# A change to a kernel

A Trainium2 kernel in raw Bass. Each change is traced through the code before it is run; then its result is given, and at the end why.

## The inputs

From the reference program:

~~~python
D_MODEL = 1024
BATCH = 1
SEQ = 512
DEPTH = 2
HEAD_DIM = 64
PLE_DIM = 256
GRID_W = 64
ROPE_THETA = 10000.0
RMS_EPS = 1e-6
D_FF = 2816
A_HEADS = 12
A_KV_HEADS = 4
A_GROUP = A_HEADS // A_KV_HEADS
A_RADIUS = 128
B_PAIRS = ((128, 1), (512, 4), (2048, 16))
B_SLOTS = 4
B_HEADS = B_SLOTS * len(B_PAIRS)
C_HEADS = D_MODEL // HEAD_DIM
NA_KH = 8
NA_KW = 16
A_Q = A_HEADS * HEAD_DIM
A_KV = A_KV_HEADS * HEAD_DIM
B_W = B_HEADS * HEAD_DIM
AB_IN = A_Q + 2 * A_KV + 3 * B_W
AB_OUT = A_Q + B_SLOTS * HEAD_DIM
C_IN = 3 * C_HEADS * HEAD_DIM
C_OUT = C_HEADS * HEAD_DIM
N_EVEN = (DEPTH + 1) // 2
N_ODD = DEPTH // 2
NEG_INF = -1e30
DEPTH_2 = 1
EPS = 1e-6
D_MIX = D_MODEL
HG_HEADS = 4
HG_DK = 128
HG_DV = 128
HG_WIDTH = HG_HEADS * HG_DV
HG_CHUNK = 64
NSA_HEADS = 8
NSA_KV_GROUPS = 2
NSA_HD = 64
NSA_WIDTH = NSA_HEADS * NSA_HD
NSA_KV = NSA_KV_GROUPS * NSA_HD
CMP_BLOCK = 32
CMP_STRIDE = 16
CMP_HIDDEN = 256
SEL_BLOCK = 64
N_SEL = 16
WINDOW = 512
Q_BLOCK = 128
TOP_K = 8
def setup_inputs(seed=0):
    out = dict(first_inputs(seed))
    for name, value in second_inputs(seed + 1).items():
        if name != "x":
            out[name + "_2"] = value
    return out
def setup_inputs(seed=0):
    import zlib
    import numpy as np
    out = dict(_drawn_inputs(seed))
    spreads = {}
    factors = {'sink_a': 56.32,
     'norm1_g_2': 2.969,
     'hg_norm_g_2': 16.467,
     'cmp_pos_k_2': 8.0,
     'cmp_b1_k_2': 60.97,
     'cmp_pos_v_2': 14.085,
     'cmp_b1_v_2': 64.0,
     'final_g_2': 7.93,
     'norm2_g_2': 4.7,
     'router_bias_2': 3.366}
    for name, (base, spread) in spreads.items():
        noise = np.random.default_rng([zlib.crc32(name.encode()), seed]).standard_normal(out[name].shape)
        drawn = base * np.exp(spread * noise) if base else spread * noise
        out[name] = __import__('jax').numpy.asarray(drawn.astype(out[name].dtype))
    for name, factor in factors.items():
        out[name] = (out[name] * factor).astype(out[name].dtype)
    return out
~~~

## The kernel

This version passes the check below. Parts that the changes do not touch are left out, as marked.

~~~python
from contextlib import ExitStack, contextmanager
import numpy as np
import concourse.bass as bass
from concourse import mybir
ALU = mybir.AluOpType
ACT = mybir.ActivationFunctionType
AX = mybir.AxisListType
F32 = mybir.dt.float32
F32R = mybir.dt.float32r
I32 = mybir.dt.int32
P = 128
T = 512
TT = T // P
D = 1024
KD = D // P
# ... lines 16 to 35 left out
NORMS = ["ffn1_0", "mix_0", "ffn2_0", "ple_0", "ffn1_1", "mix_1", "ffn2_1", "ple_1", "norm1", "first", "norm2"]
# ... lines 37 to 79 left out
        self.eng, self.sem, self.n, self.turn = eng, sem, 0, None
# ... lines 81 to 96 left out
def block_kernel(nc, dr, out, stop_at=None):
    with ExitStack() as ctx:
        def sb(name, n):
            return ctx.enter_context(nc.sbuf_tensor(name, [P, n], F32))
        def sem(name):
            return ctx.enter_context(nc.semaphore(name))
        def tiles(ap, n):
            return ap.rearrange("p (a n) -> p a n", n=n)
# ... lines 105 to 113 left out
        big = sb("big", 16384)
# ... lines 115 to 119 left out
        eye = sb("eye", P)
        ones = sb("ones", P)
        eps = sb("eps", 1)
        sq_buf = sb("sq_buf", 2 * T)
        sil_buf = sb("sil_buf", 2 * T)
        std = sb("std", T)
        rstd = sb("rstd", T)
        tmp_buf = sb("tmp_buf", 2 * T)
        acc = sb("acc", T)
# ... lines 129 to 131 left out
        ps_t = ctx.enter_context(nc.psum_tensor("ps", [P, 8 * T], F32))
        h, xn, mixed = tiles(h_buf[:, :], T), tiles(xn_buf[:, :], T), tiles(mixed_buf[:, :], T)
# ... lines 134 to 138 left out
        sq, sil, tmp = tiles(sq_buf[:, :], T), tiles(sil_buf[:, :], T), tiles(tmp_buf[:, :], T)
        ps = tiles(ps_t[:, :], T)
# ... lines 141 to 152 left out
        def col(name):
            a, n = COLS[name]
            return cols[:, a:a + n]
        x_in = [sem(f"x_in{s}") for s in range(2)]
        cols_in, consts_in = sem("cols_in"), sem("consts_in")
# ... lines 158 to 165 left out
        acc_ready = sem("acc_ready")
        sum_ready = sem("sum_ready")
        sq_ready = sem("sq_ready")
        sq_used = sem("sq_used")
        std_ready = sem("std_ready")
# ... lines 171 to 173 left out
        x_classed = sem("x_classed")
        sil_ready = sem("sil_ready")
        mul_ready = sem("mul_ready")
# ... lines 177 to 182 stand in the diff
        ada_in = [sem(f"ada_in{s}") for s in range(ADA_S)]
        dve_own = sem("dve_own")
        act_own = sem("act_own")
# ... lines 186 to 188 left out
        NORM_N = {n: k for k, n in enumerate(NORMS)}
        TILEWISE = ["ffn1_0", "ffn1_1", "norm1"]
# ... lines 191 to 196 stand in the diff
        NORM_H = {"ffn1_0": 0, "mix_0": 8, "ffn2_0": 16, "ple_0": 24, "ffn1_1": 32, "mix_1": 40, "ffn2_1": 48,
                  "ple_1": 56, "first": 64, "norm1": 72, "norm2": 80}
        XN_AT = {n: KD * k for k, n in enumerate(("norm1", "norm2"))}
        AFTER = {"ffn1_0": "mix_0", "ffn2_0": "ple_0", "ffn1_1": "mix_1", "ffn2_1": "ple_1"}
        GATED = {n: k for k, n in enumerate(("ple_0", "ple_1"))}
        SCALED = {n: k for k, n in enumerate(n for n in NORMS if n not in XN_AT and n != "first")}
        both_gains, eps_2 = small[:, 96:104], small[:, 104:105]
        SPREAD = {n: k for k, n in enumerate(("mix_0", "mix_1"))}
        HID_AT = {f"ffn{k + 1}_{l}": NF * (2 * l + k) for l in range(2) for k in range(2)}
        def plan_ab():
# ... lines 207 to 210 left out
            for p in range(6):
                for t in range(TT):
                    lo, hi = max(t - 1, 0), min(t + 2, TT)
                    n, a, b = (hi - lo) * P, (lo - t + 1) * P, 2 * (len(units) % 2)
                    units.append(dict(
# ... lines 216 to 221 left out
                        pair=p, t=t))
            for p in range(2):
                for t in range(TT):
                    tk = slice(t * P, t * P + P)
                    c0 = [[256 + (4 * g + 2 * p + hf) * HD for g in range(3)] for hf in range(2)]
                    units.append(dict(
# ... lines 228 to 235 left out
                        pair=6 + p, t=t))
            return units
        C_LO = [0, 64, 192, 256]
        def plan_c():
# ... lines 240 to 242 left out
            for p in range(8):
                for t in range(TT):
                    lo, b = C_LO[t], 2 * (len(units) % 2)
                    slot = len(units) // 2 % 3
                    units.append(dict(
# ... lines 248 to 254 left out
                        pair=p, t=t))
            return units
        R_HQ, R_HF, R_HG = 0, 4 * T, 8 * T
        R_NQ, R_NR, R_KCV, R_KSW = 12 * T, 16 * T, 20 * T, 22 * T
# ... lines 259 to 305 left out
        att = {n: sem(f"att_{n}") for n in ("mask_in", "qkv", "sc_ready", "sc_read", "exps", "probs", "pt_ready", "pts", "pv", "out",
                                            "c_ready", "c_less", "c_exp", "c_probs")}
        n_units, C_AT, turns_n = plan_n(), 3, 0
        for j, un in enumerate(n_units):
# ... lines 310 to 330 left out
        hg = {n: sem(f"hg_{n}") for n in ("mask_in", "sig", "ln", "diff", "e", "ql", "kl", "qk", "mul", "pv",
                                          "ex", "kx", "x_ps", "x_sb", "o_sq", "o_sum", "o_std", "o_out", "lbe")}
# ... lines 333 to 358 left out
        o_out = [sem(f"o_out{s}") for s in range(2)]
# ... lines 360 to 387 left out
        before, iota_t = mask[:, 0:P], mask[:, P:P + T]
# ... lines 389 to 413 left out
        def each_unit(eng, phase, part, work=None, lead=None, beside=0):
# ... lines 415 to 447 left out
        def _(sp):
# ... lines 449 to 497 left out
            for st in STAGES:
# ... lines 499 to 515 left out
                elif st == "mix_1":
                    def bias(n):
# ... lines 518 to 543 left out
                elif st == "moe":
# ... lines 545 to 557 left out
                    def load_raw(e, s, j):
                        src = dr["exp_dn" if j == 2 else "exp_gu"][bass.ds(e, 1), :, :].rearrange("a p n -> p (a n)")
# ... lines 560 to 611 left out
        def _(pe):
# ... lines 613 to 617 left out
            def turns(n):
                if n == 1:
                    yield 0
# ... lines 621 to 628 stand in the diff
                                         ).then_inc(sq_used, 1)
                else:
                    pe.wait_ge(acc_ready, SUM_N[name] + 1)
                    nc.tensor.matmul(ps[:, SUM_BANK[name], :], ones[:, :], acc[:, :], start=True, stop=True).then_inc(sum_ready, 1)
# ... lines 633 to 644 left out
            def dense(phase, operand):
# ... lines 646 to 669 left out
                else:
# ... lines 671 to 690 left out
                        last = product(1, wl, x_hi, k, stop=(k == KD - 1))
                    last.then_inc(units_done, 1)
                    if operand == "ffn1_0":
# ... lines 694 to 699 stand in the diff
                        wh, wl = tiles(w_hi[s], P), tiles(w_lo[s], P)
                        for k in range(KD):
                            last = three(ps[:, s, :], wh[:, k, :], wl[:, k, :], x_hi[:, k, :], x_lo[:, k, :],
                                         k == 0, k == KD - 1)
                        last.then_inc(units_done, 1)
            def token_major(phase):
                U = BASE[phase][0]
                for c, ch in enumerate(CHUNKS[phase]):
                    width, deep, first = ch["width"], ch["deep"], ch["first"]
# ... lines 709 to 715 stand in the diff
                        pe.wait_ge(x_classed, 2 * KD)
                    for n in range(ch["units"]):
                        s = (first + n) % 2
                        pe.wait_ge(parted, CUT[phase] + first + n + 1)
                        wh, wl = (tiles(w[s][:, 0:deep * width], width) for w in (w_hi, w_lo))
                        for t in range(TT):
                            tk = slice(t * P, t * P + P)
                            for kk in range(deep):
                                k = deep * n + kk
# ... lines 725 to 730 stand in the diff
                    pe.wait_ge(ada["used"], 8 * g + 16)
                    for m in range(4):
                        last = nc.tensor.matmul(ps[:, 3, 4 * g + m:4 * g + m + 1], ada_acc[:, j * T + m * P:j * T + m * P + P],
                                                ones[:, 0:1], start=True, stop=True)
# ... lines 735 to 799 left out
                            last = nc.tensor.matmul(ps[64 * hf:64 * hf + 64, 6 + un["pair"] % 2, un["t"] * P:un["t"] * P + P], v,
                                                    pt_part[j % 2][:, c * P:c * P + P], start=(c < 2), stop=(c >= nk - 2))
# ... lines 802 to 813 left out
            def gated():
                units = n_units
                pe.wait_ge(att["qkv"], 1)
                def turn(k, srcs):
                    if k >= 2:
                        pe.wait_ge(att["pts"], k - 1)
                    for c, src in enumerate(srcs):
                        last = nc.tensor.transpose(ps[:, 4 + k % 2, c * P:c * P + P], src, eye[:, :])
                    last.then_inc(att["pt_ready"], 1)
                for i in range(len(units) + 3):
                    if i < len(units):
                        for k, (b, n, q, kk) in enumerate(units[i]["mms"]):
                            if i > 0:
                                pe.wait_ge(att["sc_read"], 4 * i + k - 3)
                            nc.tensor.matmul(ps[:, b, 0:n], q, kk, start=True, stop=True).then_inc(att["sc_ready"], 1)
                    if i == 0:
                        pe.wait_ge(hg["o_std"], 4)
                        for un in units:
# ... lines 832 to 837 stand in the diff
                        pe.wait_ge(att["probs"], j + 1)
                        for m, k in enumerate(un["pieces"]):
                            turn(k, [n_s[j % 3][:, a:a + P] for _, a, _ in un["chunks"][4 * m:4 * m + 4]])
                        if j == C_AT:
                            pe.wait_ge(att["c_probs"], 1)
                            for hf in range(2):
                                turn(c_pieces[hf], [c_p[:, T * hf + p * P:T * hf + p * P + P] for p in range(4)])
                    if i >= 3:
                        j = i - 3
                        un = units[j]
                        pe.wait_ge(att["pts"], un["pieces"][-1] + 1)
# ... lines 849 to 855 stand in the diff
                        for c, (hf, _, v) in enumerate(un["chunks"]):
                            last = nc.tensor.matmul(ps[64 * hf:64 * hf + 64, b, un["t"] * P:un["t"] * P + P], v,
                                                    n_pt[j % 2][:, c * P:c * P + P], start=(un["first"] and c < 2), stop=False)
# ... lines 859 to 864 left out
                        last.then_inc(att["pv"], 1)
            def hgrn():
                q, kk = tiles(big[:, R_HQ:R_HF], T), tiles(big[:, R_HF:R_HG], T)
                v = tiles(big[:, R_VI:R_VSW], T)
                def values(i):
                    hd, lv = i // 8, i % 8
                    pe.wait_ge(hg["mul"], i + 1)
                    if lv == 0 and hd >= 2:
                        pe.wait_ge(hg["o_out"], hd - 1)
# ... lines 874 to 878 left out
                pe.wait_ge(evac_done, u("tok_2") + 2 + 8)
                for i in range(33):
                    hd, lv = i // 8, i % 8
                    if i < 32:
                        if lv < 7:
                            pe.wait_ge(hg["ql"], 7 * hd + lv + 1)
                            pe.wait_ge(hg["kl"], 7 * hd + lv + 1)
# ... lines 886 to 910 left out
                    if lv == 5:
                        pe.wait_ge(hg["x_sb"], hd + 1)
                        for n, (a, b) in enumerate(X_PAIRS):
                            nc.tensor.matmul(ps[:, 4 + hd % 2, b * P:b * P + P], v[:, a, hd * P:hd * P + P],
# ... lines 915 to 921 stand in the diff
                    pe.wait_ge(evac_done, U + 2)
                if n % 16 == 0:
# ... lines 924 to 951 left out
            def router():
                for k in range(KD):
                    pe.wait_ge(x_hi_ready, PART_AT["norm2"] + k + 1)
# ... lines 955 to 963 left out
            def token_major_h():
                pe.wait_ge(h_ready, H_AT["mix_2"])
                for t in range(TT):
                    if t >= 2:
                        pe.wait_ge(tab["xt_sb"], t - 1)
                    for k in range(KD):
                        last = nc.tensor.transpose(ps[:, 2 + 2 * (t % 2) + k // 4, (k % 4) * P:(k % 4) * P + P],
                                                   h[:, k, t * P:t * P + P], eye[:, :])
# ... lines 972 to 977 stand in the diff
                    if g == 1:
                        pe.wait_ge(tab["xt_sb"], 3)
                    for k in range(KD):
                        last = nc.tensor.matmul(ps[:, 2 * g + k // 4, (k % 4) * P:(k % 4) * P + P], ones[:, :],
# ... lines 982 to 1003 left out
            def turn_blocks():
                pe.wait_ge(tab["blocks"], 1)
                nc.tensor.matmul(ps[0:1, 7, 0:P], small[:, 460:461], eye[:, :], start=True, stop=True).then_inc(tab["blocks"], 1)
# ... lines 1007 to 1106 left out
            for st in STAGES:
# ... lines 1108 to 1124 left out
                elif st == "mix_0":
                    pe.wait_ge(consts_in, 48)
# ... lines 1127 to 1131 left out
                elif st == "mix_1":
                    dense("in_c", st)
                    spread_rstd(st)
                    token_major("v_c")
                    folded("c")
                    dense("out_c", "out_c")
# ... lines 1138 to 1143 stand in the diff
                    hgrn()
                    gated()
                    dense("out_2", "out_2")
                elif st == "moe":
# ... lines 1148 to 1163 left out
        def _(act):
# ... lines 1165 to 1183 left out
            def squares(name, ready, n, ks=range(KD)):
                for k in ks:
# ... lines 1186 to 1189 left out
                    if TILE_N[name] + k >= 2:
                        act.wait_ge(sq_used, TILE_N[name] + k - 1)
                    nc.scalar.activation(sq[:, k % 2, :], h[:, k, :], ACT.Square).then_inc(sq_ready, 1)
# ... lines 1193 to 1195 left out
            def weighted_squares(ks):
                for k in ks:
                    act.wait_ge(h_ready, H_AT["ple_1"] - KD + k + 1)
                    if TILE_N["norm1"] + k >= 2:
                        act.wait_ge(sq_used, TILE_N["norm1"] + k - 1)
                    nc.scalar.activation(sq[:, k % 2, :], h[:, k, :], ACT.Square, scale=both_gains[:, k:k + 1]).then_inc(sq_ready, 1)
            def raw_operand(name, m):
                if isinstance(m, int):
                    o, a, g = x_hi[:, m, :], h[:, m, :], col(f"g_{name}")[:, m:m + 1]
                else:
                    o, a, g = x_hi_buf[:, bass.ds(m * T, T)], h_buf[:, bass.ds(m * T, T)], col(f"g_{name}")[:, bass.ds(m, 1)]
# ... lines 1207 to 1220 stand in the diff
            def operand(k, *ready, shift=None):
                act.wait_ge(*ready)
                if shift is None:
                    ins = nc.scalar.activation(x_hi[:, k, :], mixed[:, k, :], ACT.Copy)
                else:
                    ins = nc.scalar.activation(x_hi[:, k, :], mixed[:, k, :], ACT.Identity, bias=shift[:, k:k + 1])
# ... lines 1227 to 1232 left out
            def ffn(st):
# ... lines 1234 to 1244 left out
                if st == "ffn1_0":
                    nc.scalar.activation(mod[:, 56:64], col("c"), ACT.Silu).then_inc(ada["c"], 1)
# ... lines 1247 to 1251 left out
            def folded(name):
                a = FOLDED[name]
                units, at = a["units"], a["at"]
                for i in range(len(units) + 4):
# ... lines 1256 to 1271 left out
                    if i < len(units):
# ... lines 1273 to 1284 left out
                        if un["last"] and un["sinks"] is not None:
                            if un["pair"] > 0:
                                act.wait_ge(fo["rden"], n)
                            for hf in range(2):
                                sink = un["sinks"][hf]
                                last = nc.scalar.activation(es_p[:, 4 * hf:4 * hf + 4], negm[:, 4 * hf:4 * hf + 4], ACT.Exp,
                                                            bias=col("sink")[:, sink:sink + 1])
                            last.then_inc(es_ready, 1)
            def gated():
# ... lines 1294 to 1297 left out
                for i in range(len(units) + 2):
# ... lines 1299 to 1307 left out
                    if i < len(units):
                        n = units[i]["n"]
                        if i >= 2:
                            act.wait_ge(att["probs"], i - 1)
                        for g in range(2):
                            for hf in range(2):
                                k = 2 * g + hf
                                act.wait_ge(att["sc_read"], 4 * i + k + 1)
                                p = n_s[i % 3][:, T * k:T * k + n]
                                nc.scalar.activation(p, p, ACT.Exp, scale=-1.0, bias=n_neg[i % 2][:, k:k + 1],
                                                     accum_out=n_den[i % 2][:, k:k + 1]).then_inc(att["exps"], 1)
                    if i == 3:
                        act.wait_ge(att["c_less"], 2)
                        nc.scalar.activation(c_p, c_p, ACT.Exp).then_inc(att["c_exp"], 1)
            def hgrn_gates():
# ... lines 1323 to 1325 left out
                nc.scalar.activation(big[:, R_HG:R_NQ], big[:, R_HG:R_NQ], ACT.Silu).then_inc(hg["sig"], 1)
# ... lines 1327 to 1330 left out
            def sigmoids():
                gt = big[:, R_GATE:R_GATE + TT * 24]
                act.wait_ge(evac_done, u("tok_2") + 2 + 8)
                link(nc.scalar.activation(gt, gt, ACT.Sigmoid))
                act.wait_ge(cm["step"], 3)
                nc.scalar.activation(cm_t, cm_t, ACT.Sigmoid, scale=GELU_C).then_inc(cm["step"], 1)
            def hgrn():
                def head_norm(hd):
# ... lines 1339 to 1345 stand in the diff
                        i = 7 * hd + lv
                        e = hg_e[i % 4]
                        act.wait_ge(hg["diff"], i + 1)
                        link(nc.scalar.activation(e, e, ACT.Abs))
                        nc.scalar.activation(e, e, ACT.Exp, scale=-1.0).then_inc(hg["e"], 1)
                        if lv == 1:
# ... lines 1352 to 1355 left out
                            for t in range(TT):
                                last = nc.scalar.activation(sil[:, 1, t * P:t * P + P], b[:, t * P:t * P + P], ACT.Exp,
                                                            scale=-1.0, bias=b[:, t * P + P - 1:t * P + P])
# ... lines 1359 to 1371 left out
            for st in STAGES:
# ... lines 1373 to 1402 left out
                elif st == "mix_0":
                    act.wait_ge(consts_in, 48)
# ... lines 1405 to 1411 left out
                elif st == "mix_1":
                    norm(st, part=False)
                    weights("in_c")
                    weights("v_c")
                    folded("c")
                    for k in range(KD):
# ... lines 1418 to 1423 stand in the diff
                    norm("first", part=False)
                    act.wait_ge(hg["lbe"], 1)
                    nc.scalar.activation(small[:, 64:72], small[:, 64:72], ACT.Exp).then_inc(hg["lbe"], 1)
                    hgrn_gates()
                    weights("tok_2")
# ... lines 1429 to 1433 left out
                    for k in range(KD):
                        operand(k, *((hg["o_out"], k + 1) if k < 4 else (att["out"], k - 3)))
                    weights("out_2")
                elif st == "moe":
                    def h_tokens(t):
# ... lines 1439 to 1447 stand in the diff
                        act.wait_ge(xn_ready, XN_AT["norm2"] + k + 1)
                        nc.scalar.activation(xn[:, k, :], xn[:, k, :], ACT.Identity, bias=mod[:, 24 + k:25 + k]
                                             ).then_inc(x_hi_ready, 1)
                    act.wait_ge(tab["tok_ps"], 1)
                    nc.scalar.activation(g2_row, ps_t[:, 0:D], ACT.Copy).then_inc(tab["tok_sb"], 1)
# ... lines 1453 to 1462 left out
                    for t in range(TT):
                        act.wait_ge(tab["pairs"], t + 1)
                        nc.scalar.activation(at_b[t], at_b[t], ACT.Copy, scale=tok_no[:, t:t + 1]).then_inc(tab["scaled"], 1)
# ... lines 1466 to 1538 left out
        def _(pool):
# ... lines 1540 to 1550 left out
            def hgrn():
                q, kk = tiles(big[:, R_HQ:R_HF], T), tiles(big[:, R_HF:R_HG], T)
                for i in range(28):
                    hd, lv = i // 7, i % 7
# ... lines 1555 to 1563 left out
            for st in STAGES:
# ... lines 1565 to 1580 left out
                else:
# ... lines 1582 to 1615 left out
                    for s in range(2):
                        pool.wait_ge(o_out[s], more_n * 16)
                    for k in range(EARLY):
                        if k == 2:
                            pool.wait_ge(o_out[0], more_n * 16 + 16)
                            pool.wait_ge(bk["gu"], more_n * 2 + 4)
                        elif k == 3:
                            pool.wait_ge(o_out[1], more_n * 16 + 16)
# ... lines 1624 to 1628 left out
                    for i, (t, k) in enumerate(LATE):
                        if i == 0:
                            for s in range(2):
                                pool.wait_ge(o_out[s], more_n * 16 + 32)
                            pool.wait_ge(o_out[0], more_n * 16 + 48)
                        if k == 7 and t == 0:
                            pool.wait_ge(o_out[1], more_n * 16 + 48)
# ... lines 1636 to 1638 left out
        def _(dve):
# ... lines 1640 to 1642 left out
            dve.sem_inc(evac_done, 2)
            dve.sem_inc(ada["used"], 8)
            def clear_squares():
                link(nc.vector.memset(acc[:, :], 0.0))
# ... lines 1647 to 1658 stand in the diff
                if isinstance(m, int):
                    o, hi, a, g = x_lo[:, m, :], x_hi[:, m, :], h[:, m, :], col(f"g_{name}")[:, m:m + 1]
                else:
                    o, hi, a = (b[:, bass.ds(m * T, T)] for b in (x_lo_buf, x_hi_buf, h_buf))
                    g = col(f"g_{name}")[:, bass.ds(m, 1)]
                hi = hi.bitcast(F32)
# ... lines 1665 to 1671 stand in the diff
                    o, a = o.rearrange("p (c r) -> p c r", r=8), by_column(a)
                link(nc.vector.reciprocal(o, a))
            def columns(name):
# ... lines 1675 to 1678 left out
                dve.sem_inc(rcol_ready, 1)
            def operand(name, shift=None):
# ... lines 1681 to 1689 left out
            def ada_half(part, i, k):
                o, w = ada_acc[:, bass.ds(i * T, T)], ada_w[k // 2 % 2][:, k % 2 * T:(k % 2 + 1) * T]
                if k % 2 == 0:
                    dve.wait_ge(ada_in[k // 2 % 2], i * 32 + 16 * (8 * part + k // 4 + 1))
                if k == 0:
                    ins = nc.vector.tensor_scalar(o, w, mod[:, 56:57], None, ALU.mult)
                else:
                    dve.wait_ge(ada["used"], i * 8 + (32 * part + 8 + k))
# ... lines 1698 to 1756 left out
            def rope_tile(src, dst, scale, order=None, cos=cos, sin=sin):
                a, c, b = src, cos, tmp[:, 0, :]
                if order is not None:
                    a, c, b, dst = order(a), order(c), order(b), dst.rearrange("p (t i) -> p t i", t=4)
# ... lines 1761 to 1803 left out
                        ins = nc.vector.tensor_tensor(d[:, :, ch["col"]:ch["col"] + width], ps[:, b:b + 4, 0:width], r, ALU.mult)
                    link(ins)
                    dve.sem_inc(evac_done, ch["units"])
            def folded(name):
# ... lines 1808 to 1812 left out
                for i in range(len(units) + 5):
                    if i < len(units):
# ... lines 1815 to 1822 left out
                        for g in range(parts):
                            for hf in range(2):
# ... lines 1825 to 1829 left out
                                last = nc.vector.tensor_tensor_reduce(
                                    out=s_part[i % 3][:, 768 * hf + at_s:768 * hf + at_s + n], in0=ps[:, b, c:c + n], in1=add,
                                    scale=-1.0, scalar=least, op0=ALU.add, op1=ALU.min, accum_out=nm)
# ... lines 1833 to 1867 left out
            def gated():
                units = n_units
                c32 = lambda ap: ap.rearrange("p (n c) -> p n c", c=32)
                def compressed(step):
                    if step == 0:
                        dve.wait_ge(att["c_ready"], 1)
# ... lines 1874 to 1876 left out
                        ins.then_inc(att["c_less"], 1)
                    elif step == 1:
                        dve.wait_ge(att["c_less"], 1)
                        link(nc.vector.tensor_reduce(c_max, c32(c_p), AX.X, ALU.max))
                        nc.vector.tensor_tensor(c32(c_p), c32(c_p), c_max[:, :, None].to_broadcast([P, 32, 32]), ALU.subtract
                                                ).then_inc(att["c_less"], 1)
                    elif step == 2:
                        dve.wait_ge(att["c_exp"], 1)
# ... lines 1885 to 1891 left out
                    elif step == 3:
                        nc.vector.tensor_tensor(c32(c_p), c32(c_p), c_fac[:, :, None].to_broadcast([P, 32, 32]), ALU.mult
                                                ).then_inc(att["c_probs"], 1)
                for i in range(len(units) + 4):
                    if i < len(units):
                        un = units[i]
                        if i >= 3:
                            dve.wait_ge(att["pt_ready"], units[i - 3]["pieces"][-1] + 1)
                        for g in range(2):
                            for hf in range(2):
                                k, n = 2 * g + hf, un["n"]
                                dve.wait_ge(att["sc_ready"], 4 * i + k + 1)
# ... lines 1904 to 1909 stand in the diff
                        compressed(step)
                    if 1 <= i <= len(units):
                        j = i - 1
                        un = units[j]
                        dve.wait_ge(att["exps"], 4 * j + 4)
                        link(nc.vector.reciprocal(n_rden, n_den[j % 2]))
# ... lines 1916 to 1921 left out
                        ins.then_inc(att["probs"], 1)
                    if i >= 4 and units[i - 4]["last"]:
                        un = units[i - 4]
                        dve.wait_ge(att["pv"], i - 3)
                        nc.vector.tensor_copy(mixed[:, 4 + un["pair"], :], ps[:, 6 + un["pair"] % 2, :]).then_inc(att["out"], 1)
            def compress_blocks():
                for kv in range(2):
                    pe_c = col("pe_k" if kv == 0 else "pe_v")
                    src = big[:, R_KCV + kv * T:R_KCV + (kv + 1) * T]
# ... lines 1931 to 1942 left out
            def compress_out():
# ... lines 1944 to 1946 left out
                dve.sem_inc(evac_done, 8)
# ... lines 1948 to 1961 left out
            def compress_heads():
                dve.wait_ge(cm["step"], 6)
                nc.vector.tensor_copy(kcmp[:, 0:N_CMP], ps[:, 7, 256:256 + N_CMP])
                for t in range(TT):
                    r = slice(32 * t, 32 * t + N_CMP)
# ... lines 1967 to 1973 stand in the diff
            def hgrn_bounds():
                lbs = small[:, 64:72]
                lg = col("lb")
# ... lines 1977 to 1980 left out
            def hgrn_gates():
# ... lines 1982 to 1985 left out
                link(nc.vector.tensor_tensor(m, lbs[:, 0:4], lbs[:, 4:8], ALU.add))
                link(nc.vector.reciprocal(small[:, 76:80], m))
# ... lines 1988 to 1993 stand in the diff
                                                  ALU.mult, ALU.add)
                link(ins)
                nc.vector.tensor_scalar(big[:, R_HF:R_HG], big[:, R_HF:R_HG], 2.0 ** -64, None, ALU.max
                                        ).then_inc(hg["ln"], 1)
            def hgrn_keys():
                dve.wait_ge(hg["ln"], 2)
                link(nc.vector.tensor_scalar(big[:, R_HF:R_HG], big[:, R_HF:R_HG], -1.0, 1.0, ALU.mult, ALU.add))
            def hgrn_sums(hd):
                for t in range(TT):
                    c = slice(t * P, t * P + P)
# ... lines 2004 to 2016 stand in the diff
                if i >= 4:
                    dve.wait_ge(hg["kl"], i - 3)
# ... lines 2019 to 2023 left out
            def hgrn_query(n):
                i, lv = 7 * (n // 8) + n % 8, n % 8
# ... lines 2026 to 2040 left out
            def hgrn():
                q, f = tiles(big[:, R_HQ:R_HF], T), tiles(big[:, R_HF:R_HG], T)
                dve.wait_ge(hg["mask_in"], 16)
                def masked(i):
                    lv = i % 8
# ... lines 2046 to 2066 left out
                for n in range(33):
                    hd, lv = n // 8, n % 8
# ... lines 2069 to 2082 left out
                    if lv == 2:
                        carried(hd)
                    if lv == 4:
                        dve.wait_ge(hg["x_ps"], hd + 1)
# ... lines 2087 to 2093 stand in the diff
                dve.wait_ge(att["mask_in"], 16)
                link(nc.vector.tensor_scalar(g3[:, :, 0], g3[:, :, 0], mask[:, N_MASK + 640:N_MASK + 641], None, ALU.mult))
                dve.sem_inc(att["qkv"], 1)
# ... lines 2097 to 2283 left out
            for st in STAGES:
# ... lines 2285 to 2334 left out
                elif st == "mix_1":
# ... lines 2336 to 2341 left out
                    dve.sem_inc(FOLDED["c"]["qkv"], 1)
# ... lines 2343 to 2345 left out
                elif st == "mix_2":
# ... lines 2347 to 2362 left out
                    dve.sem_inc(acc_ready, 1)
                    U = u("in_2") + 12
                    for k in range(4):
                        dve.wait_ge(units_done, U + k + 1)
                        src = ps[:, k % 2, :]
                        nc.vector.tensor_scalar(big[:, R_NQ + k * T:R_NQ + (k + 1) * T], src, HD ** -0.5, None, ALU.mult)
                        link(rope_tile(src, big[:, R_NR + k * T:R_NR + (k + 1) * T], HD ** -0.5))
                        dve.sem_inc(evac_done, 1)
# ... lines 2371 to 2376 stand in the diff
                    first_norm()
                    token_units("tok_2", 1, 1, R_VSW, 256)
# ... lines 2379 to 2394 left out
def _chunks(phase, w):
    out = np.zeros((8, P, UNIT), np.float32)
    for ch in CHUNKS[phase]:
        n, deep, width = ch["units"], ch["deep"], ch["width"]
        part = w[:, ch["col"]:ch["col"] + width].reshape(n, deep, P, width).transpose(0, 2, 1, 3)
# ... lines 2400 to 2405 left out
def _constants():
# ... lines 2407 to 2429 left out
    for lv in range(7):
# ... lines 2431 to 2442 left out
    return dict(mask_ab=mask_ab, mask_c=mask_c, mask_n=mask_n, mask_h=mask_h, mask_m=mask_m, rot=rot,
                eye=np.eye(P, dtype=np.float32))
def _lay_out(i):
# ... lines 2446 to 2470 left out
    bias = []
# ... lines 2472 to 2506 left out
def _program(nc, arrays, stop_at=None):
    dr = {n: nc.dram_tensor(f"in_{n}", a.shape, F32, kind="ExternalInput").ap() for n, a in arrays.items()}
    dr["tok"] = nc.dram_tensor("tokens", [T, D], F32, kind="Internal").ap()
    dr["slots"] = nc.dram_tensor("slot_rows", [MAX_BLOCKS, P, D], I32, kind="Internal").ap()
# ... lines 2511 to 2520 left out
~~~

## The check

Each version is built for the chip and then run in the instruction-level simulator with its race detector on. The run must end, and the outputs must be finite and agree with the reference within bounds. A version can fail by a data race, a semaphore race, a deadlock, NaN or inf, wrong values, a read of memory that it has not written, or a refusal by the build. The simulator fills memory that was never written with NaN and refuses most reads of bytes that still belong to an earlier tile.

## Change 1, to the kernel above

~~~diff
--- before.py
+++ after.py
@@ -177,6 +177,7 @@
         gate_ready = sem("gate_ready")
         rcol_ps = sem("rcol_ps")
         rcol_ready = sem("rcol_ready")
+        factor = sem("factor")
         hid_hi_ready = sem("hid_hi_ready")
         hid_ready = sem("hid_ready")
         ada = {n: sem(f"ada_{n}") for n in ("c", "used", "ps", "read")}
@@ -191,6 +192,9 @@
         SUMMED_ON_PE = TILEWISE[1:]
         SUM_N = {n: k for k, n in enumerate(n for n in NORMS if n not in SUMMED_ON_PE)}
         SUM_BANK = {n: 3 if n == "first" else 2 if n in ("ffn1_1", "norm1") else 7 for n in NORMS}
+        BY_TOKEN = ("ffn1_0", "norm1", "first", "norm2")
+        FACTOR_AT = {"ffn1_0": 0, "norm1": 2, "first": 4, "head0": 7, "head1": 9, "head2": 11, "head3": 13, "norm2": 15}
+        std_tok, inv_tok = std[:, 8:8 + TT], std[:, 16:16 + TT]
         TILE_N = {n: KD * k for k, n in enumerate(TILEWISE)}
         H_STAGES = ["ffn1_0", "mix_0", "ffn2_0", "ple_0", "ffn1_1", "mix_1", "ffn2_1", "ple_1", "first", "mix_2", "moe"]
         H_AT = {n: KD * (k + 1) for k, n in enumerate(H_STAGES)}
@@ -621,8 +625,28 @@
                 else:
                     with pe.Fori(0, n) as i:
                         yield i
+            def token_sums(bank, src, first=True, last=True):
+                for t in range(TT):
+                    ins = nc.tensor.matmul(ps[:, bank, t:t + 1], src[:, t * P:t * P + P], ones[:, 0:1],
+                                           start=(first and t == 0), stop=(last and t == TT - 1))
+                return ins
+            def token_rows(bank):
+                for t in range(TT):
+                    ins = nc.tensor.matmul(ps[:, bank, t * P:t * P + P], inv_tok[:, t:t + 1].to_broadcast([P, P]), eye[:, :],
+                                           start=True, stop=True)
+                return ins
+            def spread_factor(name):
+                pe.wait_ge(factor, FACTOR_AT[name] + 1)
+                token_rows(SUM_BANK[name]).then_inc(factor, 1)
             def norm_sum(name):
-                if name in SUMMED_ON_PE:
+                if name in BY_TOKEN and name in SUMMED_ON_PE:
+                    for k in range(KD):
+                        pe.wait_ge(sq_ready, TILE_N[name] + k + 1)
+                        token_sums(SUM_BANK[name], sq[:, k % 2, :], k == 0, k == KD - 1).then_inc(sq_used, 1)
+                elif name in BY_TOKEN:
+                    pe.wait_ge(acc_ready, SUM_N[name] + 1)
+                    token_sums(SUM_BANK[name], acc).then_inc(sum_ready, 1)
+                elif name in SUMMED_ON_PE:
                     for k in range(KD):
                         pe.wait_ge(sq_ready, TILE_N[name] + k + 1)
                         nc.tensor.matmul(ps[:, SUM_BANK[name], :], ones[:, :], sq[:, k % 2, :], start=(k == 0), stop=(k == KD - 1)
@@ -694,6 +718,8 @@
                         norm_sum(operand)
                 if operand in ADA_SUMS:
                     ada_sums(operand)
+                if operand == "ffn1_0":
+                    spread_factor(operand)
                 with pe.Fori(1, BASE[phase][1] // 2) as i:
                     for s in range(2):
                         unit_waits(phase, i, s)
@@ -709,7 +735,7 @@
                     hi, lo = (xc_hi, xc_lo) if ch["by_class"] else (x_hi, x_lo)
                     pe.wait_ge(evac_done, U if c == 0 else U + 2 + CHUNKS[phase][c - 1]["first"])
                     if c == 1 and phase == "tok_2":
-                        pe.wait_ge(std_ready, NORM_N["first"] + 1)
+                        pe.wait_ge(factor, FACTOR_AT["first"] + 3)
                     if c == 1 and phase in ("v_ab", "v_c"):
                         pe.wait_ge(rcol_ready, 1 if phase == "v_ab" else 2)
                     if c == 1 and ch["by_class"]:
@@ -725,6 +751,8 @@
                                 last = three(ps[:, 4 * ((c + 1) % 2) + t, 0:width], hi[:, k, tk], lo[:, k, tk],
                                              wh[:, kk, :], wl[:, kk, :], k == 0, k == KD - 1)
                         last.then_inc(units_done, 1)
+                        if phase == "tok_2" and c == 0 and n == 0:
+                            spread_factor("first")
             def ada_sums(st):
                 for j in range(4):
                     g = 4 * ADA_SUMS[st] + j
@@ -832,6 +860,10 @@
                             for hf, q, kk, c in un["cmp"]:
                                 last = nc.tensor.matmul(ps[:, 6 + hf, c:c + 32], q, kk, start=True, stop=True)
                         last.then_inc(att["c_ready"], 1)
+                    if i == 2:
+                        pe.wait_ge(factor, FACTOR_AT["head3"] + 1)
+                        pe.wait_ge(att["c_less"], 1)
+                        token_rows(7).then_inc(factor, 1)
                     if 2 <= i <= len(units) + 1:
                         j = i - 2
                         un = units[j]
@@ -849,7 +881,7 @@
                         if un["first"] and un["pair"] >= 2:
                             pe.wait_ge(att["out"], un["pair"] - 1)
                         elif un["first"]:
-                            pe.wait_ge(att["c_less"], 1)
+                            pe.wait_ge(*((att["c_less"], 1) if un["pair"] == 0 else (hg["o_out"], 4)))
                         if un["last"] and un["pair"] == 0:
                             pe.wait_ge(att["pts"], c_pieces[-1] + 1)
                         b = 6 + un["pair"] % 2
@@ -915,7 +947,12 @@
                                              xn_buf[:, n * P:n * P + P], start=False, stop=False)
                     if (lv == 2 and i > 8) or i == 32:
                         pe.wait_ge(hg["o_sq"], i // 8)
-                        nc.tensor.matmul(ps[:, 6, :], ones[:, :], sq[:, 0, :], start=True, stop=True).then_inc(hg["o_sum"], 1)
+                        if i > 16:
+                            pe.wait_ge(hg["o_out"], i // 8 - 1)
+                        token_sums(6, sq[:, 0, :]).then_inc(hg["o_sum"], 1)
+                    if lv == 6 and i > 8:
+                        pe.wait_ge(factor, FACTOR_AT[f"head{hd - 1}"] + 1)
+                        token_rows(6).then_inc(factor, 1)
             def compress_step(n):
                 U, kv, q, l = u("cmp"), n // 16, n // 4 % 4, n % 4
                 if n == 0:
@@ -972,6 +1009,8 @@
                     last.then_inc(tab["xt_ps"], 1)
                     if t == 1:
                         norm_sum("norm2")
+                    elif t == 2:
+                        spread_factor("norm2")
             def rows_of_gains():
                 pe.wait_ge(tab["diag"], 1)
                 for g in range(2):
@@ -1138,6 +1177,7 @@
                 elif st == "mix_2":
                     pe.wait_ge(evac_done, u("in_2") + 1)
                     norm_sum("norm1")
+                    spread_factor("norm1")
                     dense("in_2", "norm1")
                     norm_sum("first")
                     token_major("tok_2")
@@ -1207,14 +1247,17 @@
                 if name == "mix_1":
                     o, a = o.rearrange("p (c r) -> p c r", r=8), by_column(a)
                 nc.scalar.activation(o, a, ACT.Copy, scale=g).then_inc(x_hi_ready, 1)
+            def root_table():
+                link(nc.scalar.activation(std[:, 0:1], eps[:, 0:1], ACT.Sqrt))
             def norm(name, part=True, shift=None):
-                link(nc.scalar.activation(std[:, 0:1], eps[:, 0:1], ACT.Sqrt))
+                if name not in ("norm1", "norm2"):
+                    root_table()
                 if name in SUMMED_ON_PE:
                     act.wait_ge(sq_used, TILE_N[name] + KD)
                 else:
                     act.wait_ge(sum_ready, SUM_N[name] + 1)
-                nc.scalar.activation(std[:, :], ps[:, SUM_BANK[name], :], ACT.Sqrt,
-                                     bias=eps_2 if name == "norm1" else eps[:, 0:1], scale=1.0 / D).then_inc(std_ready, 1)
+                o, a = (std_tok, ps[:, SUM_BANK[name], 0:TT]) if name in BY_TOKEN else (std[:, :], ps[:, SUM_BANK[name], :])
+                nc.scalar.activation(o, a, ACT.Sqrt, bias=eps_2 if name == "norm1" else eps[:, 0:1], scale=1.0 / D).then_inc(std_ready, 1)
                 if part:
                     for k in range(KD):
                         operand(k, xn_ready, XN_AT[name] + k + 1, shift=shift)
@@ -1339,7 +1382,7 @@
                     act.wait_ge(hg["pv"], 8 * (hd + 1))
                     nc.scalar.activation(sq[:, 0, :], ps[:, 4 + hd % 2, :], ACT.Square).then_inc(hg["o_sq"], 1)
                     act.wait_ge(hg["o_sum"], hd + 1)
-                    nc.scalar.activation(std[:, :], ps[:, 6, :], ACT.Sqrt, bias=eps[:, 0:1], scale=1.0 / P
+                    nc.scalar.activation(std_tok, ps[:, 6, 0:TT], ACT.Sqrt, bias=eps[:, 0:1], scale=1.0 / P
                                          ).then_inc(hg["o_std"], 1)
                 for hd in range(4):
                     for lv in range(7):
@@ -1418,6 +1461,7 @@
                         operand(k, fo["out"], FOLDED["c"]["pairs"] + k + 1)
                     weights("out_c", lead=lambda: second_operand("1") if stop_at != st else None)
                 elif st == "mix_2":
+                    root_table()
                     weighted_squares(range(2, KD))
                     norm("norm1", shift=mod[:, 0:8])
                     weights("in_2")
@@ -1439,9 +1483,10 @@
                         act.wait_ge(tab["xt_ps"], t + 1)
                         b = 2 + 2 * (t % 2)
                         nc.scalar.activation(x_tok[:, t, :], ps_t[:, b * T:b * T + D], ACT.Copy).then_inc(tab["xt_sb"], 1)
+                    root_table()
                     h_tokens(0)
+                    norm("norm2", part=False)
                     h_tokens(1)
-                    norm("norm2", part=False)
                     h_tokens(2)
                     h_tokens(3)
                     for k in range(KD):
@@ -1647,12 +1692,15 @@
             def add_square(hm):
                 link(nc.vector.tensor_tensor(sq[:, 0, :], hm, hm, ALU.mult))
                 link(nc.vector.tensor_tensor(acc[:, :], acc[:, :], sq[:, 0, :], ALU.add))
+            def inverse(name):
+                dve.wait_ge(std_ready, NORM_N[name] + 1)
+                nc.vector.reciprocal(inv_tok, std_tok).then_inc(factor, 1)
             def norm(name, dst):
                 gain = col(f"g_{name}")
-                dve.wait_ge(std_ready, NORM_N[name] + 1)
-                link(nc.vector.reciprocal(rstd[:, :], std[:, :]))
+                inverse(name)
+                dve.wait_ge(factor, FACTOR_AT[name] + 2)
                 for k in range(KD):
-                    ins = nc.vector.scalar_tensor_tensor(out=dst[:, k, :], in0=h[:, k, :], scalar=gain[:, k:k + 1], in1=rstd[:, :],
+                    ins = nc.vector.scalar_tensor_tensor(out=dst[:, k, :], in0=h[:, k, :], scalar=gain[:, k:k + 1], in1=ps[:, SUM_BANK[name], :],
                                                          op0=ALU.mult, op1=ALU.mult)
                     ins.then_inc(xn_ready, 1)
             def raw_operand(name, m):
@@ -1665,7 +1713,14 @@
                 if name == "mix_1":
                     o, hi, a = o.rearrange("p (c r) -> p c r", r=8), hi.rearrange("p (c r) -> p c r", r=8), by_column(a)
                 nc.vector.scalar_tensor_tensor(out=o, in0=a, scalar=g, in1=hi, op0=ALU.mult, op1=ALU.subtract).then_inc(x_ready, 1)
+            def spread_scale(name):
+                dve.wait_ge(factor, FACTOR_AT[name] + 2)
+                return nc.vector.tensor_copy(rstd[:, :], ps[:, SUM_BANK[name], :])
             def scale(name):
+                if name in BY_TOKEN:
+                    inverse(name)
+                    link(spread_scale(name))
+                    return
                 dve.wait_ge(std_ready, NORM_N[name] + 1)
                 o, a = rstd[:, :], std[:, :]
                 if name == "mix_1":
@@ -1904,6 +1959,8 @@
                                 nc.vector.tensor_tensor_reduce(
                                     out=n_s[i % 3][:, T * k:T * k + n], in0=ps[:, k, 0:n], in1=un["mask"], scale=-1.0, scalar=3e38,
                                     op0=ALU.add, op1=ALU.min, accum_out=n_neg[i % 2][:, k:k + 1]).then_inc(att["sc_read"], 1)
+                    if i == 0:
+                        hgrn_inverse(3)
                     if i == 2:
                         hgrn_head_out(3)
                     for step in {0: (0,), 3: (1,), 4: (2, 3)}.get(i, ()):
@@ -1967,7 +2024,6 @@
                     ins = nc.vector.tensor_copy(vcmp[r, 2 * t:2 * t + 2, :], tiles(ps[r, 7, 320:320 + 2 * HD], HD))
                 link(ins)
             def first_norm():
-                scale("first")
                 for k in range(KD):
                     nc.vector.scalar_tensor_tensor(out=h[:, k, :], in0=h[:, k, :], scalar=col("g_first")[:, k:k + 1], in1=rstd[:, :],
                                                    op0=ALU.mult, op1=ALU.mult).then_inc(h_ready, 1)
@@ -1988,6 +2044,8 @@
                 lb, lb1 = small[:, 80:84], small[:, 84:88]
                 nc.vector.tensor_tensor(lb, lbs[:, 0:4], small[:, 76:80], ALU.mult)
                 link(nc.vector.tensor_tensor(lb1, lbs[:, 4:8], small[:, 76:80], ALU.mult))
+                link(spread_scale("first"))
+                dve.sem_inc(factor, 1)
                 dve.wait_ge(hg["sig"], 2)
                 for hd in range(4):
                     ins = nc.vector.tensor_scalar(f[:, hd, :], f[:, hd, :], lb1[:, hd:hd + 1], lb[:, hd:hd + 1],
@@ -2004,13 +2062,16 @@
                     ins = nc.vector.tensor_tensor_scan(hg_b[hd][:, c], ones[:, :], pt_buf[:, hd * T + c.start:hd * T + c.stop], 0.0,
                                                        ALU.mult, ALU.add)
                 link(ins)
+            def hgrn_inverse(hd):
+                dve.wait_ge(hg["o_std"], hd + 1)
+                nc.vector.reciprocal(inv_tok, std_tok).then_inc(factor, 1)
             def hgrn_head_out(hd):
-                dve.wait_ge(hg["o_std"], hd + 1)
-                link(nc.vector.reciprocal(rstd[:, :], std[:, :]))
+                dve.wait_ge(hg["o_sq"], hd + 1)
                 link(nc.vector.scalar_tensor_tensor(out=mixed[:, hd, :], in0=ps[:, 4 + hd % 2, :],
-                                                    scalar=col("hg_g")[:, hd:hd + 1], in1=rstd[:, :],
+                                                    scalar=col("hg_g")[:, hd:hd + 1], in1=tiles(big[:, R_HG:R_NQ], T)[:, hd, :],
                                                     op0=ALU.mult, op1=ALU.mult))
-                nc.vector.tensor_tensor(mixed[:, hd, :], mixed[:, hd, :], tiles(big[:, R_HG:R_NQ], T)[:, hd, :],
+                dve.wait_ge(factor, FACTOR_AT[f"head{hd}"] + 2)
+                nc.vector.tensor_tensor(mixed[:, hd, :], mixed[:, hd, :], ps[:, 6 if hd < 3 else 7, :],
                                         ALU.mult).then_inc(hg["o_out"], 1)
             def hgrn_diff(i):
                 half = 64 >> i % 7
@@ -2087,7 +2148,9 @@
                         if hd >= 1:
                             dve.wait_ge(hg["pv"], 8 * hd)
                         nc.vector.tensor_copy(xn_buf[:, 0:6 * P], ps_t[:, 2 * T:2 * T + 6 * P]).then_inc(hg["x_sb"], 1)
-                    if lv == 5 and hd >= 1:
+                    if lv == 5 and 1 <= hd < 4:
+                        hgrn_inverse(hd - 1)
+                    if lv == 7 and hd >= 1:
                         hgrn_head_out(hd - 1)
                 compress_heads()
                 g3 = gates[:, 0, :].rearrange("p (n c) -> p n c", c=3)
@@ -2371,6 +2434,7 @@
                     copy_units("in_2", 16, 2, R_KCV)
                     rope_units("in_2", 18, 2, R_KSW, 1.0)
                     dve.wait_ge(sum_ready, SUM_N["first"] + 1)
+                    inverse("first")
                     compress_blocks()
                     hgrn_gates()
                     token_units("tok_2", 0, 1, R_VI, T)
~~~

### Trace

1. Hunks in diff order.
- New semaphore `factor`; tables `BY_TOKEN`, `FACTOR_AT`; `std_tok` = std columns 8..11, `inv_tok` = columns 16..19.
- PE gains `token_sums`, `token_rows`, `spread_factor`; `norm_sum` gains per-token branches.
- `dense` spreads `ffn1_0` (bank 7) after `ada_sums`.
- `token_major("tok_2")`: chunk 1 waits `factor` 7 instead of `std_ready`; unit 0 of chunk 0 is followed by `spread_factor("first")` (bank 3).
- PE `gated`: at i == 2, rows for head 3 into bank 7; pair 1's first unit waits `o_out` 4.
- PE `hgrn`: sums and rows in bank 6.
- PE norm2 spread at t == 2, norm1 spread before `in_2`.
- ACT: `root_table` split out, `std_tok` written, norm2 moved between `h_tokens(0)` and `h_tokens(1)`.
- DVE: `inverse`, `spread_scale`; `norm` reads PSUM; `scale("first")` leaves `first_norm`, with `spread_scale("first")` in `hgrn_gates`; the head output is split in two.

2. Arithmetic. `token_sums` has stationary `src[:, t*P:t*P+P]` and moving `ones[:, 0:1]`, so column t holds one sum per token. `start` is set only at t = 0 of the first k. By the Trainium skill's PSUM page that clears the bank's bits, so columns 1..3 overwrite on first write and add afterwards. `token_rows` gives sum_k inv[k]*eye[k,n] = inv[n] on every partition. Both are legal PE reads of SBUF with outputs inside one bank. The values are right.

3. Count of `factor`: ffn1_0 1,2; norm1 3,4; first 5,6,7 (the 7 from `dve.sem_inc(factor, 1)`); heads 8,9 / 10,11 / 12,13 / 14,15; norm2 16,17. Each DVE increment precedes a PE wait for it, and DVE waits for PE's increment before its next one. No wait can be met by a different increment.

4. Does `std_tok` or bank 6 get overwritten too early in `hgrn`? Sums are issued at i = 10, 18, 26, 32. From i = 18 PE waits `o_out` i//8-1, i.e. 1, 2, 3. Head 0's reciprocal (n = 13) and its bank 6 read (n = 15) precede `o_out` 1, so the sum at 18 and ACT's next sqrt follow them. Rows at i = 14 follow `factor` 8, hence `o_std` 1, so ACT has left bank 6. Closed.

5. Does the later head output stall PE? DVE at n = 15 needs 9, from PE i = 14, which needs 8 from DVE n = 13. `values(16)` needs `o_out` 1, and the sum at i = 18 needs the same. Heads 1 and 2 repeat at 22/23 and 30/31. The printed order is acyclic.

6. Head 3. DVE at gated i = 0 raises 14, and `compressed(0)` then raises `c_less` to 1. PE at i = 2 waits both and writes bank 7; DVE at i = 2 reads it and raises `o_out` 4. Pair 1 (bank 7) waits `o_out` 4. Bank 5 is read first after `hg["o_sq"]` 4, which keeps ACT's read apart. The wait at PE i = 2 comes after unit 2's scores, so DVE can reach its i = 2. Closed.

7. norm2. PE at t == 2 needs `xt_sb` 1, given by `h_tokens(0)`, then 16. ACT's norm follows `h_tokens(0)` and needs only `norm_sum` at t == 1. No cycle. The later users of bank 7 in moe are partly left out. For norm1, the dense loop uses banks 0 and 1 while DVE reads bank 2.

8. `first`: does moving `scale("first")` earlier on DVE close a cycle? DVE's order is `inverse("first")`, `compress_blocks()`, `hgrn_gates()`. Inside the last, `link(spread_scale("first"))` waits for `factor` 6. That stands ahead of `dve.wait_ge(hg["sig"], 2)` and of the clamp that raises `hg["ln"]` to 1.

9. The 6 comes from PE's `spread_factor("first")`, placed after `last.then_inc(units_done, 1)` for c == 0, n == 0 of `tok_2`. PE reaches it only after `pe.wait_ge(parted, CUT[phase] + first + n + 1)` with first = n = 0, so the first `tok_2` weight unit must already be split.

10. ACT's order in `mix_2` is `norm("first", part=False)`, the `lbe` exponential, `hgrn_gates()`, then `weights("tok_2")`. The splitting in `weights("tok_2")` therefore stands behind ACT's whole `hgrn_gates`. The Trainium skill's PSUM page states that the ScalarE queue is strict FIFO, so a blocked wait there holds that splitting back.

11. Does ACT's `hgrn_gates` wait on DVE's? DVE raises `ln` once, in its own `hgrn_gates`, and `hgrn_keys` waits for `hg["ln"]` 2 before overwriting R_HF with 1 - f. The second increment has to come from the reader that takes the logarithm of the clamped gates, which `hgrn_sums` consumes from `pt_buf`. The natural place is ACT after a wait for `ln` 1. ACT's printed part shows the Silu with `sig` 1; the four lines after it are left out. They must hold the `sig` 2 producer and have room for that logarithm. ACT's `hgrn` has no place for it ahead of the printed head loop.

12. With the logarithm there, and unit 0 split in `weights("tok_2")`, the ring closes: DVE waits `factor` 6; PE waits `parted`; ACT's `weights("tok_2")` stands behind its wait for `ln` 1; DVE raises `ln` only after the `factor` wait. Before the change `scale("first")` sat in `first_norm`, after this handshake and after `token_units("tok_2", 0, ...)`, and it needed no PE work of `tok_2`. The new edge is DVE's dependence on a `tok_2` unit.

13. What could open the ring: a logarithm placed among the left-out lines after `weights("tok_2")`, or a splitting of unit 0 that does not stand behind ACT's `hgrn_gates`. Neither is printed. The ffn1_0 spread behind `ada_sums` also depends on left-out DVE order.

14. Weighing: values, counts and the head pipeline close. The riskiest new wait is `spread_scale("first")` inside DVE's `hgrn_gates`. The printed orders of all three engines lead toward a circular wait on every schedule, with one link inferred. The forecast is a hang, with real doubt because that link is not printed.

Verdict before the run: it deadlocks (chance of passing: 45 in 100).

### Result

The version failed with a data race.

~~~text
RaceCondition: Single-core race (core 0)
READ(eye) without proper synchronization with prior op WRITE(eye) that updates consts_in to 16, but this READ only waited on consts_in >= 0. The prior op is SDMA packets on HWDGE queue of SP (qSPDynamicHW) engines 0,1,2,3,4,5,6,7,8,9,10,11,12,13,14,15 (#4 on engine 0).
Prior Instruction I-56 :  SP DMACopy out=[dt.float32@eye_set:[[128, 128], [1, 128]]] in=[dt.float32@in_eye_set:[[128, 128], [1, 128]]] queue=qSPDynamicHW mode=Copy oob_is_err=True cce_op=AluOpType.bypass single_packet=False ant_dge_precooked=True  update:S[consts_in]+=16
Current Instruction I-1400 :  PE Matmult wait:S[factor]>=1 out=[dt.float32@ps_set+3584:[[4096, 128], [1, 128]]] in=[dt.float32@eye_set:[[128, 128], [1, 128]], dt.float32@std_set+16:[[512, 128], [0, 128]]] start_tensor_calc=True stop_tensor_calc=True tile_size=(128, 128) tile_position=(0, 0) 
~~~

## Trying a fix

The message pairs SP's DMA I-56, which writes `eye` and takes `consts_in` to 16, with PE's matmul I-1400, which reads `eye` having waited only for `consts_in` >= 0. The wait shown, `factor` >= 1, the stationary `std_set+16` (`inv_tok`) and the output `ps_set+3584` (7 * 512, bank 7) identify the first matmul of `token_rows` in `spread_factor("ffn1_0")`. Before the change, the first printed PE wait for these constants was `pe.wait_ge(consts_in, 48)` in `mix_0`. The added call in `dense` moves a read of `eye` ahead of it, and `factor` says nothing about that DMA. PE needs the constants' wait before this read. It must be 48: a DMA's 16 engine increments arrive separately, so 16 could be met by increments of the other loads on `consts_in`. All other printed `token_rows` calls come after `mix_0`.

~~~diff
--- before.py
+++ after.py
@@ -720,4 +720,5 @@
                     ada_sums(operand)
                 if operand == "ffn1_0":
+                    pe.wait_ge(consts_in, 48)
                     spread_factor(operand)
                 with pe.Fori(1, BASE[phase][1] // 2) as i:
~~~

The wait puts the landing of `eye` before the first `token_rows`, and 48 is the total that `mix_0` already waits for. The new risk is that a load counted in 48 stands behind `ffn1_0` work on SP, which would hang; `eye` is issued early, so the others likely are too. The ring that steps 8 to 12 describe around `spread_scale("first")` remains possible, because it rests on left-out lines. Passing is more likely than not. Chance of passing: 66 in 100.

The patched version passed the check.

The run confirms the cause and the cure: the wait puts the load of `eye` before PE's first printed use of it, and the feared hang did not come; the patched version was not run on a chip. That other loads feed `consts_in` is a guess at left-out lines, drawn from 48. The change is kept whole; PE's rows for `ffn1_0` now also wait for whatever else 48 counts.

## Why change 1 failed

A read of loaded bytes must be ordered after the load, for example by the reading engine's own wait for the full count on the load's semaphore or by a wait on work that itself stands after such a wait. Before the change, PE's wait in `mix_0` gave that order to the printed uses; `factor` 1, from DVE's `reciprocal(inv_tok, std_tok)`, covers only the other operand. The chip is exposed too: the Trainium skill's DMA page says that only the full count means the data has landed, so an early read could take stale bytes and give wrong row factors.

The trace in hindsight. Step 2 went wrong. It declared `token_rows` "legal PE reads of SBUF" with the right values, and took `eye` as loaded without asking which wait covers the first read. Step 1 listed the `ffn1_0` spread, but step 3 only counted its `factor` increments and step 13 returned to it for DVE order alone. Two printed places raised the question: `spread_factor(operand)` under `if operand == "ffn1_0":`, and `pe.wait_ge(consts_in, 48)` first under `elif st == "mix_0":`.

The deadlock of steps 8 to 13 hung on an assumed logarithm in ACT's `hgrn_gates` waiting for `ln` 1. Step 11's claim that the four lines after the Silu must hold the `sig` 2 producer was not supported either: lines 1323 to 1325 before it are also left out, and the Silu itself could give `sig` 2. The patched version keeps the order of those steps and ends, so the ring is refuted in the simulator; which line opens it is not printed. Step 14 is wrong with it where it has the printed orders lead toward a circular wait on every schedule, and so is the verdict.

The totals of step 3 stand. Its sentence that DVE waits for PE's increment before its next one does not hold between 7 and 8, which DVE raises in a row, but this does no harm.

To carry over. When a change makes an earlier stage read a DMA-loaded constant, find that engine's first wait on the load's semaphore and check that it, or for example a wait on work that itself stands after the load's full count, comes before the new read; a wait on a compute producer of the other operand, as here DVE's `reciprocal`, covers the load only if that producer is itself ordered after it.
